# A change to a kernel

A Trainium2 kernel in Tile. Each change is traced through the code before it is run; then its result is given, and at the end why.

## The inputs

From the reference program:

~~~python
D_MODEL = 1024
BATCH = 1
SEQ = 1024
DEPTH = 1
N_M = 4
HD_M = 128
MW = N_M * HD_M
MLSTM_CHUNK = 128
CONV_W = 5
N_A = 4
HD_A = 64
AW = N_A * 2 * HD_A
D_MIX = MW + AW
Q_BLOCK = 128
REL_BUCKETS = 32
REL_MAX_DIST = 128
D_FF = 4 * D_MODEL
EPS = 1e-6
C_QK_M = 0
C_V_M = 2 * MW
C_O_M = 3 * MW
C_G = 4 * MW
C_Q_A = C_G + 4 * N_M
C_K_A = C_Q_A + AW
C_V_A = C_K_A + AW
D_IN = C_V_A + AW
kernel_name = 'hybrid_mlstm_diffattn_block'
_drawn_inputs = setup_inputs
def setup_inputs(seed: int = 0) -> dict:
    key = jax.random.key(seed)
    ks = jax.random.split(key, 20)
    f32 = jnp.float32
    nrm = lambda k, s, sc: jax.random.normal(k, s, f32) * sc
    forget_base = jnp.array([0.0, 1.0, 0.0, 1.0], f32)[:, None] * jnp.linspace(3.0, 6.0, N_M, dtype=f32)[None, :]
    return {
        'x': nrm(ks[0], (BATCH, SEQ, D_MODEL), 1.0),
        'norm1_g': 1.0 + nrm(ks[1], (DEPTH, D_MODEL), 0.02),
        'w_in': nrm(ks[2], (DEPTH, D_MODEL, D_IN), D_MODEL ** -0.5),
        'conv_w': nrm(ks[3], (DEPTH, CONV_W, 2 * MW), CONV_W ** -0.5),
        'conv_b': nrm(ks[4], (DEPTH, 2 * MW), 0.01),
        'gate_b': forget_base[None] + nrm(ks[5], (DEPTH, 4, N_M), 0.1),
        'mlstm_norm_g': 1.0 + nrm(ks[6], (DEPTH, MW), 0.02),
        'q_norm_g': 1.0 + nrm(ks[7], (DEPTH, HD_A), 0.02),
        'k_norm_g': 1.0 + nrm(ks[8], (DEPTH, HD_A), 0.02),
        'lambdas': nrm(ks[9], (DEPTH, 4, HD_A), 0.1),
        'diff_norm_g': 1.0 + nrm(ks[10], (DEPTH, AW), 0.02),
        'rel_bias': nrm(ks[11], (REL_BUCKETS, N_A), 0.5),
        'w_out': nrm(ks[12], (DEPTH, D_MIX, D_MODEL), D_MIX ** -0.5),
        'norm2_g': 1.0 + nrm(ks[13], (DEPTH, D_MODEL), 0.02),
        'w_ff1': nrm(ks[14], (DEPTH, D_MODEL, D_FF), D_MODEL ** -0.5),
        'w_ff2': nrm(ks[15], (DEPTH, D_FF, D_MODEL), D_FF ** -0.5),
    }
def setup_inputs(seed=0):
    import zlib
    import numpy as np
    out = dict(_drawn_inputs(seed))
    spreads = {}
    factors = {'conv_b': 8.0,
     'mlstm_norm_g': 7.942,
     'q_norm_g': 5.437,
     'k_norm_g': 5.831,
     'lambdas': 5.165,
     'diff_norm_g': 5.466,
     'norm2_g': 3.322}
    for name, (base, spread) in spreads.items():
        noise = np.random.default_rng([zlib.crc32(name.encode()), seed]).standard_normal(out[name].shape)
        drawn = base * np.exp(spread * noise) if base else spread * noise
        out[name] = __import__('jax').numpy.asarray(drawn.astype(out[name].dtype))
    for name, factor in factors.items():
        out[name] = (out[name] * factor).astype(out[name].dtype)
    return out
~~~

## The kernel

This version passes the check below. Parts that the changes do not touch are left out, as marked.

~~~python
import math
from contextlib import ExitStack, nullcontext
import concourse.bass as bass
import concourse.tile as tile
from concourse import mybir
from concourse._compat import with_exitstack
from concourse.masks import make_identity
F32 = mybir.dt.float32
F32R = mybir.dt.float32r
AF = mybir.ActivationFunctionType
ALU = mybir.AluOpType
PSUM = bass.MemoryType.PSUM
P = 128
S = 1024
D = 1024
KT = D // P
NC = S // P
NH = 4
HB = 512
EPS = 1e-6
# ... lines 21 to 26 stand in the diff
V_CB = 48
V_MG = 56
V_DG = 60
V_G2 = 64
V_QG = 72
V_KG = 73
V_GI = 74
V_GF = 75
# ... lines 35 to 37 left out
def hybrid_block_kernel(ctx: ExitStack, tc: tile.TileContext, xT, w_v, w_kg, w_c, w_va, w_qa, w_o, w_1, w_2, vec, rel, onehot, outT):
    nc = tc.nc
    const = ctx.enter_context(tc.tile_pool(reuse_waits="tile", name="const", bufs=1))
    m_dram = tc.dram_tile([64, P], F32, name="m_dram")
    sc_dram = tc.dram_tile([64, P], F32, name="sc_dram")
    dec_dram = tc.dram_tile([64, 1], F32, name="dec_dram")
    bt_dram = tc.dram_tile([NH, 2048], F32, name="bt_dram")
    vm_dram = tc.dram_tile([NC, P, 512], F32, name="vm_dram")
    va_dram = tc.dram_tile([NC, P, 512], F32, name="va_dram")
# ... lines 47 to 52 stand in the diff
    ones = const.tile([P, P], F32, name="ones")
    nc.gpsimd.memset(ones, 1.0)
    vecs = const.tile([P, V_N], F32, name="vecs")
    nc.sync.dma_start(vecs[:, 0:V_CW], vec[:, 0:V_CW])
    def vcol(i, n=1):
        return vecs[:, i : i + n]
    cst = const.tile([P, 32], F32, name="cst")
    lnk = cst[:, 0:1]
    nc.gpsimd.memset(lnk, 0.5 * math.log(P))
    one11 = ones[0:1, 0:1]
# ... lines 63 to 69 stand in the diff
        nc.vector.tensor_scalar(dg, vcol(V_DG, 4), math.sqrt(P) * (1.0 - LAM_INIT), None, op0=ALU.mult)
        nc.vector.tensor_scalar(g2, vcol(V_G2, 8), math.sqrt(D), None, op0=ALU.mult)
        nc.vector.tensor_scalar(nqk, vcol(V_QG), vcol(V_KG), -8.0, op0=ALU.mult, op1=ALU.mult)
        for i in range(2):
            l = vcol(V_LM + 128 * i, 64)
            nc.vector.tensor_tensor_reduce(
                l, l, vcol(V_LM + 128 * i + 64, 64), 1.0, 0.0, ALU.mult, ALU.add, lms[:, i : i + 1]
            )
        nc.scalar.activation(lms, lms, AF.Exp)
        nc.vector.tensor_tensor(nlam, lms[:, 1:2], lms[:, 0:1], op=ALU.subtract)
        nc.vector.tensor_scalar(nlam, nlam, -LAM_INIT, None, op0=ALU.add)
# ... lines 81 to 84 left out
    actx = ExitStack()
    apool = actx.enter_context(tc.tile_pool(reuse_waits="tile", name="apool", bufs=1))
    hhi = [apool.tile([P, S], F32R, name=f"hhi{k}") for k in range(KT)]
    hlo = [apool.tile([P, S], F32R, name=f"hlo{k}") for k in range(KT)]
    rb = apool.tile([P, S], F32, name="rb")
    rcol = apool.tile([P, NC], F32, name="rcol")
    def split_tiles(pool, tag, bufs, raw_pool, raw_bufs, lo_eng, name, width=1024):
        raw = raw_pool.tile([P, width], F32, tag="raw", name=f"raw_{name}", bufs=raw_bufs)
        hi = pool.tile([P, width], F32R, tag=f"{tag}h", name=f"hi_{name}", bufs=bufs)
        lo = pool.tile([P, width], F32R, tag=f"{tag}l", name=f"lo_{name}", bufs=bufs)
        def load(src, at, n):
            sl = slice(at, at + n)
            nc.sync.dma_start(raw[:, sl], src[:, sl])
            with issued():
                nc.scalar.activation(hi[:, sl], raw[:, sl], AF.Copy)
            lo_eng.tensor_tensor(lo[:, sl], raw[:, sl], hi[:, sl].bitcast(F32), op=ALU.subtract)
        return hi, lo, load
    def split(pool, src, tag, raw_pool, bufs, raw_bufs, lo_eng, name):
        hi, lo, load = split_tiles(pool, tag, bufs, raw_pool, raw_bufs, lo_eng, name)
        load(src, 0, 1024)
        return hi, lo
    latest = [None]
    copied, earlier = [None], []
    def act(*args, **kw):
        copied[0] = nc.scalar.activation(*args, **kw).ins
    def issued():
        i = earlier[-4] if len(earlier) >= 4 else None
        return tc.issue_after(i) if i is not None else nullcontext()
    loaded = [None]
    def mm3(out, ahi, alo, bhi, blo, start, stop):
        nc.tensor.matmul(out, ahi, bhi, start=start, stop=False)
        nc.tensor.matmul(out, ahi, blo, start=False, stop=False)
        latest[0] = nc.tensor.matmul(out, alo, bhi, start=False, stop=stop).ins
    w2ctx, wctx = ExitStack(), ExitStack()
    wpools = [(w2ctx.enter_context(tc.tile_pool(reuse_waits="tile", name="wpool2", bufs=1)), 2)]
    wpools.append((wctx.enter_context(tc.tile_pool(reuse_waits="tile", name="wpool3", bufs=1)), 3))
    wturn = [0]
    def wstage(name, lo_eng):
        pool, bufs = wpools[0 if len(wpools) == 1 or wturn[0] % 5 < 2 else 1]
        wturn[0] += 1
        return split_tiles(pool, "w", bufs, wpools[0][0], 2, lo_eng, name, 1056)
    def wsplit(src, name, lo_eng=None, n=1024):
        hi, lo, load = wstage(name, lo_eng or nc.gpsimd)
        load(src, 0, n)
        return hi[:, 0:n], lo[:, 0:n]
    gctx = ExitStack()
    gp = gctx.enter_context(tc.tile_pool(reuse_waits="tile", name="gates", bufs=1, side="right"))
    kgctx = ExitStack()
    kgp = kgctx.enter_context(tc.tile_pool(reuse_waits="tile", name="kgp", bufs=1, side="right"))
    sctx = ExitStack()
    stp = sctx.enter_context(tc.tile_pool(reuse_waits="tile", name="start", bufs=2, side="right"))
    with tc.tile_pool(reuse_waits="tile", name="ps0", bufs=8, space=PSUM) as ps0:
        acc = stp.tile([P, S], F32, name="acc", bufs=1)
        pv = [ps0.tile([P, HB], F32, tag="pv", name=f"pv{t}") for t in range(NC)]
        for _ in range(12):
            nc.tensor.matmul(pv[0][:, 0:P], ones, ones, start=True, stop=True)
        for k in range(KT):
            parts = (4, 2)[k] if k < 2 else 1
            n = S // parts
# ... lines 144 to 146 left out
            for i in range(parts):
                sl = slice(i * n, (i + 1) * n)
                if k == 0 and i == 0:
                    wload(w_v[0], 0, HB)
                elif k > 1 and k % 2 == 0:
                    wload(w_v[k // 2], 0, 1024)
                load = nc.sync.dma_start(xt[:, sl], xT[k][:, sl])
                if k == 0 and i == parts - 1:
                    wload(w_v[0], HB, HB)
                nc.scalar.activation(hhi[k][:, sl], xt[:, sl], AF.Copy, scale=vcol(V_G1 + k))
                nc.vector.scalar_tensor_tensor(
                    hlo[k][:, sl], xt[:, sl], vcol(V_G1 + k), hhi[k][:, sl].bitcast(F32), op0=ALU.mult, op1=ALU.subtract
                )
            if k == 0:
                nc.gpsimd.tensor_tensor(acc, xt, xt, op=ALU.mult)
            else:
                sq = stp.tile([P, S], F32, tag="sq", name=f"sq{k}")
                if k < 2:
                    nc.gpsimd.tensor_tensor(sq, xt, xt, op=ALU.mult)
                else:
                    nc.scalar.activation(sq, xt, AF.Square)
                nc.gpsimd.tensor_tensor(acc, acc, sq, op=ALU.add)
            o = (k % 2) * HB
            ops = [(hhi[k], whi), (hlo[k], whi), (hhi[k], wlo)]
            order = [(t, i) for i in range(3) for t in range(NC)] if k == 0 else [(t, i) for t in range(NC) for i in range(3)]
            for t, i in order:
                a, b = ops[i]
                nc.tensor.matmul(
                    pv[t], a[:, t * P : (t + 1) * P], b[:, o : o + HB], start=k == 0 and i == 0, stop=k == KT - 1 and i == 2
# ... lines 176 to 182 left out
        for t in range(NC):
            if t % 2 == 0:
                nc.scalar.activation(vr[t], pv[t], AF.Copy)
            else:
                nc.vector.tensor_copy(vr[t], pv[t])
    mctx = ExitStack()
    psM = mctx.enter_context(tc.tile_pool(reuse_waits="tile", name="psM", bufs=2, space=PSUM))
    psctxA = ExitStack()
    psA = psctxA.enter_context(tc.tile_pool(reuse_waits="tile", name="psA", bufs=2, space=PSUM))
    pending = []
    rate = [1, 1]
    def step():
# ... lines 195 to 197 left out
        with tc.issue_after(latest[0]):
            while n > 0 and pending:
                try:
                    next(pending[0])
# ... lines 202 to 207 left out
    def proj(src, name):
        earlier.append(copied[0])
        whi, wlo = wsplit(src, name)
        p = psA.tile([P, S], F32, tag="pj", name=f"pj_{name}")
        for half in range(2):
            sl = slice(half * HB, (half + 1) * HB)
            for k in range(KT):
                kk = slice(k * P, (k + 1) * P)
                mm3(p[:, sl], whi[:, kk], wlo[:, kk], hhi[k][:, sl], hlo[k][:, sl], k == 0, k == KT - 1)
# ... lines 217 to 219 left out
    def head_norm(pool, src, z, t, name):
        zt = z
# ... lines 222 to 236 left out
    def head_turn(pool, tag, bufs, z, g, is_q):
        dst = q_dram if is_q else k_dram
# ... lines 239 to 241 left out
        for h in range(NH):
# ... lines 243 to 246 left out
            if is_q:
                pr = p.rearrange("p (b t) -> p b t", t=P)[:, :, ::-1]
                zv = zz.rearrange("p i (b t) -> p i b t", t=P)
# ... lines 250 to 264 left out
    def distance_bias():
# ... lines 266 to 272 left out
        for i in range(4):
            sl = slice(i * HB, (i + 1) * HB)
# ... lines 275 to 283 left out
    def first_norms():
        pc = psM.tile([P, HB], F32, tag="sA", name="prc")
# ... lines 286 to 297 left out
    zs = [kgp.tile([P, 4, HB], F32, tag="z", name=f"z{i}", bufs=2) for i in range(2)]
    pkg = {}
    for t in range(NC):
        if t < NC - 1:
# ... lines 302 to 304 left out
            for n, (k, a, j) in enumerate((k, a, j) for k in range(KT) for a in ts for j in range(2)):
                tt = slice(a * P, (a + 1) * P)
                hi, lo = wkg[k // 2]
# ... lines 308 to 339 left out
        nc.scalar.activation(w, w, AF.Exp, scale=-1.0)
# ... lines 341 to 366 left out
        for (rows, _), at in zip(dirs, (P - 1, 0)):
# ... lines 368 to 405 left out
        for (rows, _), at in zip(dirs, (P - 1, 0)):
# ... lines 407 to 417 left out
        for i, (src, dst) in enumerate(((u, ucol), (ws, wcol), (fl, fcol))):
# ... lines 419 to 421 left out
    def row_block(src, name, lo_eng, done):
        w = [wsplit(src[i], f"{name}{i}", lo_eng) for i in range(4)]
        for tp in range(NC // 2):
            p = psA.tile([P, S], F32, tag="pj", name=f"p{name}{tp}")
            last = tp == NC // 2 - 1
            order = [(j, k) for k in range(KT) for j in range(2)] if last else [(j, k) for j in range(2) for k in range(KT)]
# ... lines 428 to 442 left out
    zs.append(kgp.tile([P, 4, HB], F32, tag="z", name="z2", bufs=2))
# ... lines 444 to 454 left out
    mpool = mpctx.enter_context(tc.tile_pool(reuse_waits="tile", name="mpool", bufs=1, side="right"))
# ... lines 456 to 471 left out
    def mlstm(h, q, k):
# ... lines 473 to 476 left out
        idx = lambda d, c: d * 32 + h * 8 + c
        kts = []
        for g in range(2):
# ... lines 480 to 483 left out
            kt = mpool.tile([P, HB], F32, tag="kt", name=f"kt{h}{g}", bufs=2)
# ... lines 485 to 517 left out
        for g in range(2):
# ... lines 519 to 538 left out
            for i in range(4):
                sl = slice((4 * g + i) * P, (4 * g + i + 1) * P)
# ... lines 541 to 550 left out
        for g in range(2):
            e, qs = es[g]
            to = mpool.tile([P, 4, 2, 129], F32, tag="to", name=f"to{h}{g}", bufs=2)
            for i in range(4):
                c = 4 * g + i
                sl = slice(i * P, (i + 1) * P)
# ... lines 557 to 580 left out
            nc.gpsimd.tensor_tensor(hf, hf, nd[:, 12:16][:, :, None].to_broadcast([P, 4, P]), op=ALU.mult)
            tos.append(to)
            yield
        turns.append(mlstm_turn(h, tos))
    def mlstm_turn(h, tos):
        for g in range(2):
# ... lines 587 to 590 left out
            mf = mpool.tile([P, HB], F32, tag="kt", name=f"mf{h}{g}", bufs=2)
            act(mf, po, AF.Copy, scale=mg[:, h : h + 1])
# ... lines 593 to 595 left out
    for h in range(NH):
        q = conv(h, "q")
        k = conv(4 + h, "k")
        pending.append(mlstm(h, q, k))
    def va_done(t, p):
        vt = z1[:, t % 4]
        nc.scalar.activation(vt, p, AF.Copy, scale=rcol[:, t : t + 1])
# ... lines 603 to 605 left out
    pending.append(turns.pop())
    drain()
    mpctx.close()
    gctx.close()
    psctxA.close()
    mctx.close()
    wctx.close()
    wpools.pop()
    bctx = ExitStack()
    tpool = bctx.enter_context(tc.tile_pool(reuse_waits="tile", name="tpool", bufs=1, side="right"))
    mix = [[None] * KT for _ in range(2)]
    mix[0][NH:] = [tpool.tile([P, 2, HB], F32R, name=f"mix0{NH + h}") for h in range(NH)]
    spctx = ExitStack()
    spool = spctx.enter_context(tc.tile_pool(reuse_waits="tile", name="spool", bufs=1))
    psctx = ExitStack()
    psB = psctx.enter_context(tc.tile_pool(reuse_waits="tile", name="psB", bufs=1, space=PSUM))
    for tag, bufs in (("pl", 2), ("pav", 1), ("pw", 1)):
        psB.tile([P, S if tag == "pl" else HB], F32, tag=tag, name=f"{tag}_first", bufs=bufs)
    def output_gates():
        for h in range(NH):
            whi, wlo = wsplit(w_c[8 + h], f"o{h}", nc.vector if h < 2 else nc.gpsimd)
            for g in range(2):
                sl = slice(g * HB, (g + 1) * HB)
                p = psB.tile([P, HB], F32, tag="pw", name=f"po{h}{g}")
                for k in range(KT):
                    kt = slice(k * P, (k + 1) * P)
                    mm3(p, whi[:, kt], wlo[:, kt], hhi[k][:, sl], hlo[k][:, sl], k == 0, k == KT - 1)
# ... lines 633 to 637 left out
                nc.vector.tensor_tensor(so, p, rb[:, sl], op=ALU.mult)
                nc.scalar.activation(so, so, AF.Tanh, scale=0.5)
                nc.vector.scalar_tensor_tensor(so, so, 1.0, mf, op0=ALU.add, op1=ALU.mult)
                mm = spool.tile([P, 2, HB], F32R, tag="mm", name=f"mm{h}{g}")
                nc.scalar.activation(mm[:, 0], so, AF.Copy)
                nc.gpsimd.tensor_tensor(mm[:, 1], so, mm[:, 0].bitcast(F32), op=ALU.subtract)
# ... lines 644 to 648 left out
    for half in range(2):
        for h in range(NH):
            head = Item()
            for qi in range(4):
                it = Item()
                it.h, it.half, it.qi, it.qb, it.head = h, half, qi, 4 * half + qi, head
                items.append(it)
    def att_load(it):
        h, half, hd = it.h, it.half, it.head
# ... lines 658 to 666 left out
        first = h * 2048 + 128 * (4 - 4 * half)
        nc.sync.dma_start(hd.toe, bass.AP(tensor=bt_dram.tensor, offset=bt_dram.offset + first, ap=[[1, P], [1, NTOE]]))
        hd.v = tpool.tile([P, NC, P], F32, tag="v", name=f"v{half}{h}", bufs=2)
        nc.sync.dma_start(hd.v, va_dram[:, :, h * P : (h + 1) * P].rearrange("c p v -> p c v"))
    def att_logits(it):
# ... lines 672 to 674 left out
        for m in range(2):
            pl = psB.tile([P, S], F32, tag="pl", name=f"pl{qb}{h}{m}", bufs=2)
            for i in range(2):
                for kh in range(2):
                    sl = slice(kh * HB, (kh + 1) * HB)
                    nc.tensor.matmul(
                        pl[:, sl], hd.q[:, m, i, qi * P : (qi + 1) * P], hd.kk[:, m, sl], start=i == 0, stop=i == 1
# ... lines 682 to 684 left out
            nc.vector.tensor_tensor_reduce(
                lt, pl, hd.toe[:, off : off + S], 1.0, 3.0e38, ALU.add, ALU.min, sm[:, m : m + 1]
            )
            nc.scalar.activation(lt, lt, AF.Exp, bias=sm[:, m : m + 1], scale=-1.0, accum_out=sm[:, 2 + m : 3 + m])
            it.l.append(lt)
    def att_values(it):
        h, qb, sm = it.h, it.qb, it.sm
        s0, s1, rc = sm[:, 2:3], sm[:, 3:4], sm[:, 4:5]
        nc.vector.reciprocal(rc, s1)
        nc.vector.tensor_scalar(rc, rc, s0, nlam, op0=ALU.mult, op1=ALU.mult)
        a = it.l[0]
        nc.vector.scalar_tensor_tensor(a, it.l[1], rc, a, op0=ALU.mult, op1=ALU.add)
        ats = []
        for j2 in range(2):
            pa = psB.tile([P, HB], F32, tag="pa", name=f"pa{qb}{h}{j2}", bufs=2)
            for j in range(4):
                nc.tensor.transpose(pa[:, j * P : (j + 1) * P], a[:, (4 * j2 + j) * P : (4 * j2 + j + 1) * P], ident)
            at = tpool.tile([P, HB], F32, tag="at", name=f"at{qb}{h}{j2}", bufs=2)
            if j2 == 0:
                nc.vector.tensor_copy(at, pa)
            else:
                nc.scalar.activation(at, pa, AF.Copy)
            ats.append(at)
        pav = psB.tile([P, HB], F32, tag="pav", name=f"pav{qb}{h}")
        for c in range(NC):
            at = ats[c // 4][:, (c % 4) * P : (c % 4 + 1) * P]
            nc.tensor.matmul(pav[:, 0:P], at, it.head.v[:, c], start=c == 0, stop=c == NC - 1)
        it.on = tpool.tile([P, P], F32, tag="on", name=f"on{qb}{h}", bufs=6)
        nc.scalar.activation(it.on, pav[:, 0:P], AF.Square, accum_out=sm[:, 5:6])
        nc.gpsimd.tensor_scalar(sm[:, 6:7], s0, s0, P * EPS, op0=ALU.mult, op1=ALU.mult)
        nc.gpsimd.tensor_tensor(sm[:, 7:8], sm[:, 5:6], sm[:, 6:7], op=ALU.add)
        rsqrt(sm[:, 7:8], sm[:, 7:8], 1)
        nc.vector.tensor_scalar(it.on, pav[:, 0:P], sm[:, 7:8], None, op0=ALU.mult)
    def att_turn(items):
        h, half = items[0].h, items[0].half
        po = psB.tile([P, HB], F32, tag="pav", name=f"pt{half}{h}")
        for it in items:
            nc.tensor.transpose(po[:, it.qi * P : (it.qi + 1) * P], it.on, ident)
        pr = po.rearrange("p (b t) -> p b t", t=P)[:, :, ::-1]
        mv = mix[half][NH + h].rearrange("p i (b t) -> p i b t", t=P)
        nc.scalar.activation(mv[:, 0], pr, AF.Copy, scale=dg[:, h : h + 1])
# ... lines 726 to 733 stand in the diff
            nc.gpsimd.dma_start(mix[half][h], mx_dram[h][half])
    r2, acc = {}, {}
    def out_product(half, psum):
        sl = slice(half * HB, (half + 1) * HB)
        acc[half] = opool.tile([P, HB], F32, tag="yacc", name=f"yacc{half}")
        order = (0, 1, 2, 3, 4, 5, 6, 7) if half == 0 else (4, 5, 6, 0, 1, 2, 3, 7)
        ps, ws = {}, {}
        def load(n):
            if n < KT:
                ws[n] = split(opool, w_o[n], "wo", opool, 3, 2, nc.gpsimd if half == 0 else nc.vector, f"wo{half}{n}")
                if half == 0:
                    nc.sync.dma_start(y[half][n], xT[n][:, sl])
        def part(n, first, end):
            if first == 0:
# ... lines 748 to 751 left out
                ps[n] = psum(n)
            (whi, wlo), p = ws[n], ps[n]
            for j in range(first, end):
                k = order[j]
                kt = slice(k * P, (k + 1) * P)
                mm3(p, whi[:, kt], wlo[:, kt], mix[half][k][:, 0], mix[half][k][:, 1], j == 0, j == KT - 1)
# ... lines 758 to 761 left out
        else:
            part(0, 0, KT - 1)
            part(1, 0, KT // 2)
            yield
            part(1, KT // 2, KT - 1)
        for n in range(KT):
            if half == 1 and n < 2:
                part(n, KT - 1, KT)
            else:
                part(n, 0, KT // 2)
                yield
                part(n, KT // 2, KT)
            p = ps[n]
            yt = y[half][n]
            if half == 1:
                nc.sync.dma_start(yt, xT[n][:, sl])
            nc.vector.tensor_tensor(yt, p, yt, op=ALU.add)
            if n == 0:
                nc.scalar.activation(acc[half], yt, AF.Square)
            else:
# ... lines 782 to 809 stand in the diff
    for _ in range(5):
        step()
    rate[0] = 0.8
    for n in range(34):
        if n < 32:
            att_logits(items[n])
        if n % 4 == 1 and n + 3 < 32:
            with tc.issue_after(loaded[0]):
                att_load(items[n + 3])
        if n % 4 == 2 and n > 2:
            att_turn(items[n - 6 : n - 2])
        if n == 14:
            drain()
            spctx.close()
# ... lines 824 to 830 stand in the diff
            load_mix(0)
            work = out_product(0, lambda n: psB.tile([P, HB], F32, tag="pw", name=f"pw0{n}"))
            next(work)
        if n == 17:
            rate[0] = 1
            pending.append(work)
        step()
        if n > 1:
            att_values(items[n - 2])
# ... lines 840 to 909 stand in the diff
    o = np.zeros((32, 2048), np.float32)
    for i in range(2047):
        d = i - 1023
        n = sum(abs(d) >= f for f in first)
        o[n + (16 if d > 0 else 0), i] = -1.0
    return o
def kernel(x, norm1_g, w_in, conv_w, conv_b, gate_b, mlstm_norm_g, q_norm_g, k_norm_g, lambdas,
           diff_norm_g, rel_bias, w_out, norm2_g, w_ff1, w_ff2):
    import numpy as np
    import concourse.bacc as bacc
    from concourse.bass_utils import run_bass_kernel_spmd
    w = np.asarray(w_in)[0]
    def ctile(m):
        n = m.shape[1] // P
        return np.ascontiguousarray(m.reshape(-1, P, n, P).transpose(2, 1, 0, 3)).reshape(n, P, -1)
    def block(m):
        return np.ascontiguousarray(m.reshape(4, 2, P, 512).transpose(0, 2, 1, 3)).reshape(4, P, 1024)
# ... lines 927 to 944 left out
    ins = {
        "xT": np.ascontiguousarray(np.asarray(x)[0].T).reshape(KT, P, S),
        "w_v": block(w[:, 1024:1536]),
        "w_kg": kg.reshape(4, P, 1056),
        "w_c": ctile(cols),
        "w_va": block(w[:, 3088:3600]),
        "w_qa": block(w[:, 2064:2576]),
        "w_o": ctile(np.asarray(w_out)[0]),
        "w_1": ctile(np.asarray(w_ff1)[0]),
        "w_2": np.ascontiguousarray(np.asarray(w_ff2)[0]).reshape(N_FF, P, 1024),
        "vec": vec,
# ... lines 956 to 962 stand in the diff
        args.append(nc.dram_tensor(f"in_{name}_dram", a.shape, mybir.dt.from_np(a.dtype), kind="ExternalInput").ap())
    out = nc.dram_tensor("out_0_dram", (KT, P, S), F32, kind="ExternalOutput").ap()
    with tile.TileContext(nc) as tc:
        hybrid_block_kernel(tc, *args, out)
    r = run_bass_kernel_spmd(nc, [arrays], core_ids=[0])
    got = r.results[0]["out_0_dram"]
    return np.ascontiguousarray(np.asarray(got).reshape(D, S).T).reshape(1, S, D)
~~~

## The check

Each version is built for the chip and then run in the instruction-level simulator with its race detector on. The run must end, and the outputs must be finite and agree with the reference within bounds. A version can fail by a data race, a semaphore race, a deadlock, NaN or inf, wrong values, a read of memory that it has not written, or a refusal by the build. The simulator fills memory that was never written with NaN and refuses most reads of bytes that still belong to an earlier tile. Tile gives a tile its slot at its first write; tiles of one tag take their slots in the order in which the code first writes them, while other ready work may be reordered; a deadlock over slots is found when the kernel is built. The race detector takes semaphore waits and drains, with what follows from them, as order. Queue order serves between TensorE's matmuls and transposes, except in the row-tile case below; on another engine it does not order a compute instruction's write after an earlier compute instruction's read, whatever the distance. It also counts as data races, when nothing orders them, two engines on one PSUM bank and 32-partition quadrant, reads included; two matmuls from different row tiles of one tiling mode into one bank and quadrant; and two Pool instructions in which different Q7 cores both read or both write the same 16 partitions, the cores being counted from each operand's start partition. A wait on an engine's compute instruction covers its earlier compute instructions. Most reads of SBUF or PSUM bytes last written under another tensor's name are refused, padding included.

## Change 1, to the kernel above

~~~diff
--- before.py
+++ after.py
@@ -21,6 +21,8 @@
 LAM_INIT = 0.8 - 0.6 * math.exp(-0.3 * 0)
 BIG = 1e30
 N_FF = 32
+N_PAIR = N_FF // 2
+N_FIRST = 6
 NTOE = 1408
 V_G1 = 0
 V_CW = 8
@@ -47,6 +49,9 @@
     k_dram = [[tc.dram_tile([2, 64, 2, HB], F32, name=f"k_dram{h}{g}") for g in range(2)] for h in range(NH)]
     q_dram = [[tc.dram_tile([64, 2, 2, HB], F32, name=f"q_dram{h}{g}") for g in range(2)] for h in range(NH)]
     mf_dram = [[tc.dram_tile([P, HB], F32, name=f"mf_dram{h}{g}") for g in range(2)] for h in range(NH)]
+    y_dram = [[tc.dram_tile([P, HB], F32, name=f"y_dram{l}{n}") for n in range(KT)] for l in range(2)]
+    x_dram = [tc.dram_tile([P, HB], F32, name=f"x_dram{c}") for c in range(N_FIRST)]
+    g_dram = [[tc.dram_tile([2, P, HB], F32, name=f"g_dram{i}_{j}") for j in range(N_PAIR // 2)] for i in range(7)]
     mx_dram = [[tc.dram_tile([P, 2, HB], F32, name=f"mx_dram{h}{g}") for g in range(2)] for h in range(NH)]
     ident = const.tile([P, P], F32, name="ident")
     make_identity(nc, ident)
@@ -63,7 +68,7 @@
     mhalf = const.tile([P, 16], F32, name="mhalf")
     nc.gpsimd.memset(mhalf, -0.5)
     def rsqrt(out, x, n):
-        nc.gpsimd.tensor_tensor(out, x, mhalf[:, 0:n], op=ALU.pow)
+        return nc.gpsimd.tensor_tensor(out, x, mhalf[:, 0:n], op=ALU.pow)
     mg, dg, g2, nqk, lms, nlam = (cst[:, a:b] for a, b in ((4, 8), (8, 12), (12, 20), (20, 21), (22, 24), (24, 25)))
     def parameters():
         nc.vector.tensor_scalar(mg, vcol(V_MG, 4), 0.5 * math.sqrt(P), None, op0=ALU.mult)
@@ -726,8 +731,6 @@
         nc.vector.scalar_tensor_tensor(
             mv[:, 1], pr, dg[:, h : h + 1], mv[:, 0].bitcast(F32), op0=ALU.mult, op1=ALU.subtract
         )
-    uhi = [[None] * KT for _ in range(2)]
-    ulo = [[None] * KT for _ in range(2)]
     def load_mix(half):
         for h in range(NH):
             mix[half][h] = opool.tile([P, 2, HB], F32R, tag=f"mix{h}", name=f"mix{half}{h}")
@@ -782,28 +785,21 @@
                 sq = opool.tile([P, HB], F32, tag="ysq", name=f"ysq{half}{n}", bufs=1)
                 nc.scalar.activation(sq, yt, AF.Square)
                 nc.vector.tensor_tensor(acc[half], acc[half], sq, op=ALU.add)
-            if half == 1:
-                second_norm(half, n)
+            nc.scalar.dma_start(y_dram[half][n], yt)
             yield
     def row_norms(half):
-        pc = psF.tile([P, HB], F32, tag="pf", name=f"pr2{half}", bufs=3)
+        pc = psF.tile([P, HB], F32, tag="q2", name=f"pr2{half}")
         for t in range(4):
             nc.tensor.matmul(pc[:, t : t + 1], acc[half][:, t * P : (t + 1) * P], ones[:, 0:1], start=True, stop=True)
-        rc = opool.tile([P, 4], F32, name=f"rc2{half}")
+        rc = mpool2.tile([P, 4], F32, tag="rc", name=f"rc2{half}")
         nc.vector.tensor_scalar(rc, pc[:, 0:4], D * EPS, None, op0=ALU.add)
         rsqrt(rc, rc, 4)
         yield
-        p = psF.tile([P, HB], F32, tag="pf", name=f"pb2{half}", bufs=3)
+        p = psF.tile([P, HB], F32, tag="q3", name=f"pb2{half}")
         for t in range(4):
             nc.tensor.matmul(p[:, t * P : (t + 1) * P], rc[:, t : t + 1].to_broadcast([P, P]), ident, start=True, stop=True)
-        r2[half] = upool.tile([P, HB], F32, name=f"r2{half}")
+        r2[half] = mpool2.tile([P, HB], F32, tag=("v", "w")[half], name=f"r2{half}")
         nc.vector.tensor_copy(r2[half], p)
-    def second_norm(half, n):
-        hi = uhi[half][n] = upool.tile([P, HB], F32R, name=f"uhi{half}{n}")
-        lo = ulo[half][n] = upool.tile([P, HB], F32R, name=f"ulo{half}{n}")
-        g = g2[:, n : n + 1]
-        nc.scalar.activation(hi, y[half][n], AF.Copy, scale=g)
-        nc.vector.scalar_tensor_tensor(lo, y[half][n], g, hi.bitcast(F32), op0=ALU.mult, op1=ALU.subtract)
     att_load(items[0])
     pending.append(output_gates())
     rate[0] = 1
@@ -824,7 +820,8 @@
             w2ctx.close()
             actx.close()
             ypool = ctx.enter_context(tc.tile_pool(reuse_waits="tile", name="ypool", bufs=1))
-            y = [[ypool.tile([P, HB], F32, name=f"y0_{n}") for n in range(KT)]]
+            yq = [[ypool.tile([P, 2, HB], F32, tag=f"y0_{j}", name=f"y0_{j}") for j in range(KT // 2)]]
+            y = [[yq[0][n // 2][:, n % 2] for n in range(KT)]]
             cctx = ExitStack()
             opool = cctx.enter_context(tc.tile_pool(reuse_waits="tile", name="opool", bufs=1))
             mix[1][NH:] = [opool.tile([P, 2, HB], F32R, name=f"mix1{NH + h}") for h in range(NH)]
@@ -840,70 +837,424 @@
     drain()
     load_mix(1)
     def psum1(n):
-        tag, bufs = (("pw", 1), ("pa", 2))[n] if n < 2 else ("pf", 3)
-        return (psB if n < 2 else psF).tile([P, HB], F32, tag=tag, name=f"pw1{n}", bufs=bufs)
+        if n < 2:
+            return psB.tile([P, HB], F32, tag=("pw", "pa")[n], name=f"pw1{n}", bufs=n + 1)
+        return psF.tile([P, HB], F32, tag=f"q{4 + n % 4}", name=f"pw1{n}")
     work = out_product(1, psum1)
     next(work)
     att_turn(items[28:32])
     bctx.close()
-    upool = ctx.enter_context(tc.tile_pool(reuse_waits="tile", name="upool", bufs=1, side="right"))
-    y.append([upool.tile([P, HB], F32, name=f"y1_{n}") for n in range(KT)])
+    mctx2, fctx = ExitStack(), ExitStack()
+    mpool2 = mctx2.enter_context(tc.tile_pool(reuse_waits="tile", name="mpool2", bufs=1, side="right"))
+    y1pool = mctx2.enter_context(tc.tile_pool(reuse_waits="tile", name="y1pool", bufs=1, side="right"))
+    xctx = ExitStack()
+    xpool = xctx.enter_context(tc.tile_pool(reuse_waits="tile", name="xpool", bufs=1, side="right"))
+    yq.append([y1pool.tile([P, 2, HB], F32, tag=f"y1_{j}", name=f"y1_{j}") for j in range(KT // 2)])
+    y.append([yq[1][n // 2][:, n % 2] for n in range(KT)])
+    def parts(pool, name, shape, tag=None, bufs=1):
+        return [pool.tile(shape, F32R, tag=f"{tag or name}{x}", name=f"{name}{x}", bufs=bufs) for x in "hl"]
+    def cut_hi(dst, src, idx=slice(None)):
+        nc.scalar.activation(dst[0][idx], src, AF.Copy)
+    def cut_lo(dst, src, idx=slice(None)):
+        nc.vector.tensor_tensor(dst[1][idx], src, dst[0][idx].bitcast(F32), op=ALU.subtract)
+    def cut(*args):
+        cut_hi(*args)
+        cut_lo(*args)
+    xf = {i: parts(xpool, f"x{i}", [P, 4, HB]) for i in (1, 2)}
+    wa = [parts(mpool2, f"wa{i}", [P, 2, HB]) for i in range(2)]
+    wb, we = (parts(mpool2, n, [P, 2, HB]) for n in ("wb", "we"))
+    wd = [parts(mpool2, f"wd{i}", [P, HB]) for i in range(2)]
+    raw_e, raw_o = {}, {}
+    def load_e(c, again=False):
+        raw_e[c] = mpool2.tile([P, 2, HB], F32, tag="re", name=f"re{c}{'b' if again else ''}", bufs=2)
+        nc.sync.dma_start(raw_e[c].rearrange("p a b -> p (a b)"), w_1[2 * c])
+    def load_o(c):
+        if c % 2 == 0:
+            raw_o[c] = mpool2.tile([P, 2, HB], F32, tag="ro", name=f"ro{c}")
+        else:
+            raw_o[c] = ypool.tile([P, 2, HB], F32, tag="y0_0", name=f"ro{c}")
+        nc.sync.dma_start(raw_o[c].rearrange("p a b -> p (a b)"), w_1[2 * c + 1])
+    def w_a(c):
+        return (*wa, wb, we)[c] if c < 4 else wa[c % 2]
+    def normed(l, j):
+        for n in (2 * j, 2 * j + 1):
+            nc.vector.scalar_tensor_tensor(y[l][n], y[l][n], g2[:, n : n + 1], r2[l], op0=ALU.mult, op1=ALU.mult)
+    def block(k, l):
+        return [yq[l][2 * k], yq[l][2 * k + 1]]
+    def x_part(i, src, j):
+        return xf[i], src[j], (slice(None), slice(2 * j, 2 * j + 2))
+    load_e(0)
+    load_e(1)
     next(work)
     psctx.close()
     psF = ctx.enter_context(tc.tile_pool(reuse_waits="tile", name="psF", bufs=1, space=PSUM))
+    norms = row_norms(0)
+    next(norms)
     for n, _ in enumerate(work):
         if n == 1:
-            norms = row_norms(0)
-            next(norms)
-        if n == 3:
             next(norms, None)
-        if n < 4:
-            second_norm(0, 2 * n)
-            second_norm(0, 2 * n + 1)
-    w1s, ffs = {}, {}
-    def ff_in(f, half, between=None):
-        if f not in w1s:
-            w1s[f] = split(upool, w_1[f], "w1", upool, 2, 2, nc.gpsimd, f"w1_{f}")
-        w1h, w1l = w1s[f]
-        p = psF.tile([P, HB], F32, tag="pf", name=f"pf{f}{half}", bufs=3)
-        for k in range(KT):
+        if 2 <= n < 6:
+            j = n - 2
+            normed(0, j)
+            cut(*x_part(1 + j // 2, block(j // 2, 0), j % 2))
+        if 5 <= n < 9:
+            cut(w_a(n - 5), raw_e[n - 5])
+            if n < 7:
+                load_e(n - 3)
+    cctx.close()
+    x2pool = fctx.enter_context(tc.tile_pool(reuse_waits="tile", name="x2pool", bufs=1))
+    xf |= {i: parts(x2pool, f"x{i}", [P, 4, HB]) for i in (3, 6, 5, 7, 4)}
+    order = ctx.enter_context(ExitStack())
+    order.enter_context(tc.manual_schedule())
+    table = []
+    def when(t, f, *args):
+        table.append((t, len(table), f, args))
+    bank = {}
+    def product(p, wf, wi, i, start, stop):
+        for k in range(4):
             kt = slice(k * P, (k + 1) * P)
-            mm3(p, w1h[:, kt], w1l[:, kt], uhi[half][k], ulo[half][k], k == 0, k == KT - 1)
-            if between is not None and k == KT // 2 - 1:
-                next(between, None)
-        return p
-    def ff_square(p, f, half):
-        r = upool.tile([P, HB], F32, tag="r", name=f"r{f}{half}", bufs=2)
-        nc.vector.scalar_tensor_tensor(r, p, 0.0, r2[half], op0=ALU.max, op1=ALU.mult)
-        sh = fpool.tile([P, HB], F32R, tag="sh", name=f"sh{f}{half}", bufs=6)
-        sl = fpool.tile([P, HB], F32R, tag="sl", name=f"sl{f}{half}", bufs=6)
-        s = upool.tile([P, HB], F32, tag="s", name=f"s{f}{half}", bufs=2)
-        nc.gpsimd.tensor_tensor(s, r, r, op=ALU.mult)
-        nc.scalar.activation(sh, s, AF.Copy)
-        nc.vector.tensor_tensor(sl, s, sh.bitcast(F32), op=ALU.subtract)
-        ffs[f, half] = sh, sl
+            wh, wl = (x[wi][:, kt] for x in wf)
+            xh, xl = (x[:, k] for x in xf[i])
+            go = start and k == 0
+            nc.tensor.matmul(p, wh, xh, start=go, stop=False, skip_group_check=True)
+            nc.tensor.matmul(p, wh, xl, start=False, stop=False, skip_group_check=True)
+            nc.tensor.matmul(p, wl, xh, start=False, stop=stop and k == 3, skip_group_check=True)
+    def psum(c, x):
+        q = 4 * (c % 2) + x
+        if x == 0 and c < N_FIRST:
+            q = (0, 1, 4, 5, 6, 7)[c]
+        bank[c, x] = psF.tile([P, HB], F32, tag=f"q{q}", name=f"m{c}_{x}")
+        return bank[c, x]
+    at = lambda i: (slice(None), i)
+    ops = {
+        1: lambda c: product(psum(c, 0), w_a(c), at(0), 1, True, True),
+        2: lambda c: product(bank[c, 0], w_a(c), at(1), 2, False, True),
+        6: lambda c: product(psum(c, 1), wb, at(0), 6, True, True),
+        5: lambda c: product(psum(c, 2), we, at(1), 5, True, True),
+        7: lambda c: product(psum(c, 3), we, at(0), 7, True, True),
+        3: lambda c: product(bank[c, 2], wb, at(1), 3, False, True),
+        4: lambda c: product(bank[c, 3], wd[c % 2], at(slice(None)), 4, False, True),
+    }
+    ends_at, begin = {}, {}
+    for c in range(N_FIRST):
+        when(max(2 * c - 1, 0), ops[1], c)
+        ends_at[1, c] = max(2 * c, 1)
+        t = min(2 * c + 2, 2 * N_FIRST - 1)
+        when(t, ops[2], c)
+        ends_at[2, c] = t + 1
+    t = 2 * N_FIRST
+    for c in range(N_PAIR):
+        begin[c] = t
+        for i in (6, 5, 7, 3, 4) if c < N_FIRST else (1, 6, 5, 7, 2, 3, 4):
+            when(t, ops[i], c)
+            t += 1
+            ends_at[i, c] = t
+    begin[N_PAIR] = T2 = t
+    t1, tv, tw, sq1, sq2, gs1, gs2 = {}, {}, {}, {}, {}, {}, {}
+    sub, add = ALU.subtract, ALU.add
+    def mlp_tile(tag, c, bufs=1):
+        return mpool2.tile([P, HB], F32, tag=tag, name=f"{tag}_{c}", bufs=bufs)
+    def store(i, c, src):
+        nc.sync.dma_start(g_dram[i - 1][c // 2][c % 2], src)
+    def relu2(t, src=None):
+        nc.scalar.activation(t, t if src is None else src, AF.Relu)
+        nc.scalar.activation(t, t, AF.Square)
+    def keep1(c):
+        t1[c] = mlp_tile("x1", c, 2)
+        nc.scalar.activation(t1[c], bank[c, 0], AF.Copy)
+    def first_sq1(c):
+        sq1[c] = mlp_tile("v", f"s{c}")[:, None]
+        relu2(sq1[c][:, 0], bank[c, 0])
+    def new_sq1(c):
+        sq1[c] = y1pool.tile([P, 2, HB], F32, tag="y1_0", name=f"sq1_{c}")
+    def s11(c):
+        new_sq1(c)
+        relu2(sq1[c][:, 0], bank[c, 0])
+    def again_x1(c):
+        t1[c] = mlp_tile("x1", f"b{c}", 2)
+        nc.sync.dma_start(t1[c], x_dram[c])
+    def again_s11(c):
+        new_sq1(c)
+        nc.sync.dma_start(sq1[c][:, 0], g_dram[0][c // 2][c % 2])
+    def make_v(c):
+        tv[c] = mlp_tile("v", c)
+        nc.vector.tensor_tensor(tv[c], bank[c, 1], t1[c], op=sub)
+    def make_w(c):
+        tw[c] = mlp_tile("w", c)
+        nc.vector.tensor_tensor(tw[c], tv[c], bank[c, 2], op=sub)
+    def c22(c):
+        sq2[c] = y1pool.tile([P, 2, HB], F32, tag="y1_1", name=f"sq2_{c}")
+        nc.vector.tensor_tensor(sq2[c][:, 1], tw[c], bank[c, 3], op=sub)
+    def c12(c):
+        nc.vector.tensor_tensor(sq1[c][:, 1], bank[c, 2], tv[c], op=sub)
+    def c21(c):
+        nc.vector.tensor_tensor(sq2[c][:, 0], tv[c], bank[c, 3], op=sub)
+    def sums1(c):
+        gs1[c] = y1pool.tile([P, 2, HB], F32, tag="y1_2", name=f"gs1_{c}")
+        nc.vector.tensor_tensor(gs1[c][:, 0], sq2[c][:, 1], sq1[c][:, 1], op=sub)
+        nc.vector.tensor_tensor(gs1[c][:, 1], sq1[c][:, 0], sq1[c][:, 1], op=sub)
+    def sums2(c):
+        gs2[c] = y1pool.tile([P, 2, HB], F32, tag="y1_3", name=f"gs2_{c}")
+        nc.vector.tensor_tensor(gs2[c][:, 0], sq2[c][:, 1], gs1[c][:, 1], op=add)
+    def sums3(c):
+        nc.vector.tensor_tensor(gs2[c][:, 1], gs2[c][:, 0], sq2[c][:, 0], op=sub)
+    for c in range(N_PAIR):
+        e = {i: ends_at[i, c] + 0.01 for i in ops}
+        when(e[1], keep1, c)
+        if c < N_FIRST:
+            when(e[1] + 0.6, lambda c: nc.sync.dma_start(x_dram[c], t1[c]), c)
+            when(e[2], first_sq1, c)
+            when(e[2] + 0.9, lambda c: store(1, c, sq1[c][:, 0]), c)
+            when(begin[c] - (0.6 if c > 0 else 2), again_x1, c)
+            when(begin[c] + 1.2, again_s11, c)
+        else:
+            when(e[2], s11, c)
+            when(e[2] + 0.9, lambda c: store(1, c, sq1[c][:, 0]), c)
+        when(e[6], make_v, c)
+        when(e[5], make_w, c)
+        when(e[7], c22, c)
+        when(e[7] + 0.3, lambda c: relu2(sq2[c][:, 1]), c)
+        when(e[7] + 1.1, lambda c: store(3, c, sq2[c][:, 1]), c)
+        when(e[3], c12, c)
+        when(e[3] + 0.3, lambda c: relu2(sq1[c][:, 1]), c)
+        when(e[4], c21, c)
+        when(e[4] + 0.3, lambda c: relu2(sq2[c][:, 0]), c)
+        when(e[4] + 0.28, sums1, c)
+        when(e[4] + 0.8, sums2, c)
+        when(e[4] + 1.3 if c + 1 < N_FIRST else e[4] + 1.4, sums3, c)
+        for d, i, f in ((0.9, 7, lambda c: gs1[c][:, 0]), (0.95, 5, lambda c: gs1[c][:, 1]), (1.0, 2, lambda c: sq2[c][:, 0]),
+                        (1.3, 6, lambda c: gs2[c][:, 0]), (1.9, 4, lambda c: gs2[c][:, 1])):
+            when(e[4] + d, lambda c, i, f: store(i, c, f(c)), c, i, f)
+    def sum_s(c):
+        nc.vector.tensor_tensor(raw_o[c][:, 1], raw_o[c][:, 0], raw_o[c][:, 1], op=add)
+    def sum_7(c):
+        nc.vector.tensor_tensor(raw_o[c][:, 0], raw_o[c][:, 0], raw_e[c][:, 0], op=add)
+    def sum_u(c):
+        nc.vector.tensor_tensor(raw_e[c][:, 0], raw_e[c][:, 0], raw_o[c][:, 1], op=add)
+    def sum_3(c):
+        nc.vector.tensor_tensor(raw_e[c][:, 1], raw_e[c][:, 1], raw_e[c][:, 0], op=add)
+    parts_of = {
+        "a": lambda c: (w_a(c), raw_e[c]),
+        "d": lambda c: (wd[c % 2], raw_o[c][:, 1]),
+        "u": lambda c: (wb, raw_e[c][:, 0], at(0)),
+        "3": lambda c: (wb, raw_e[c][:, 1], at(1)),
+        "e": lambda c: (we, raw_o[c]),
+    }
+    def when_cut(hi, lo, x, c):
+        when(hi, lambda: cut_hi(*parts_of[x](c)))
+        when(lo, lambda: cut_lo(*parts_of[x](c)))
+    def when_sum(t, f, c):
+        when(t, f, c)
+    for n in range(1, N_PAIR):
+        b = begin[n - 1]
+        if n == 1:
+            when_cut(b + 2.2, b + 2.45, "d", n)
+            when(b + 2.5, sum_s, n)
+            when(b + 2.6, sum_7, n)
+            when(b + 3.1, sum_u, n)
+            when_cut(b + 3.45, b + 4.3, "u", n)
+            when(b + 4.4, sum_3, n)
+            when_cut(b + 3.8, b + 5.35, "e", n)
+            when_cut(b + 5.4, b + 5.9, "3", n)
+        elif n <= N_FIRST:
+            when_cut(b + 0.9, b + 1.55, "d", n)
+            when(b + 1.6, sum_s, n)
+            when(b + 2.3, sum_7, n)
+            when(b + 2.31, sum_u, n)
+            when_cut(b + 2.55, b + 2.8, "u", n)
+            when(b + 3.3, sum_3, n)
+            when_cut(b + 2.9, b + 3.55, "e", n)
+            when_cut(b + 4.02, b + 4.25, "3", n)
+        else:
+            when_cut(b + 2.5, b + 3.3, "d", n)
+            when(b + 3.35, sum_s, n)
+            when(b + 4.3, sum_7, n)
+            when(b + 4.35, sum_u, n)
+            when(b + 4.4, sum_3, n)
+            when_cut(b + 5.3, b + 5.6, "e", n)
+            when_cut(b + 5.8, b + 6.2, "u", n)
+            when_cut(b + 7.5, b + 8.1, "3", n)
+        if n >= N_FIRST:
+            when_cut(b + 1.5, b + 2.1, "a", n)
+        if n + 2 < N_PAIR:
+            when(begin[n] + (0.95 if n == 1 else -0.4 if n <= N_FIRST else 1.2), load_e, n + 2, n + 2 < N_FIRST)
+            when(begin[n] + (0.95 if n == 1 else -0.8), load_o, n + 2)
+    b11, b21, b12, b22 = block(0, 0), block(1, 0), block(0, 1), block(1, 1)
+    def diff(out, a, b, op, j):
+        nc.vector.tensor_tensor(out[j], a[j], b[j], op=op)
     norms = row_norms(1)
-    first = [ff_in(0, 0, norms)]
-    next(norms, None)
-    first.append(ff_in(1, 0))
-    cctx.close()
-    fpool = ctx.enter_context(tc.tile_pool(reuse_waits="tile", name="fpool", bufs=1))
-    for ch in range(N_FF // 2):
-        w2s = [split(fpool, w_2[2 * ch + i], "w2", fpool, 4, 3, nc.vector if ch == 0 else nc.gpsimd, f"w2_{2 * ch + i}") for i in range(2)]
-        for half in range(2):
-            for i in range(2):
-                f = 2 * ch + i
-                p = first[i] if ch == 0 and half == 0 else ff_in(f, half)
-                ff_square(p, f, half)
-        for half in range(2):
-            for n in range(KT):
-                nn = slice(n * P, (n + 1) * P)
-                p = psF.tile([P, HB], F32, tag="p2", name=f"p2{ch}{half}{n}", bufs=5)
-                for i in range(2):
-                    mm3(p, w2s[i][0][:, nn], w2s[i][1][:, nn], *ffs[2 * ch + i, half], i == 0, i == 1)
-                nc.vector.tensor_tensor(y[half][n], p, y[half][n], op=ALU.add)
-                if ch == N_FF // 2 - 1:
-                    nc.sync.dma_start(outT[n][:, half * HB : (half + 1) * HB], y[half][n])
+    when(1.0, next, norms)
+    when(2.0, next, norms, None)
+    for j, t in enumerate((2.4, 3.6, 4.1, 4.6)):
+        when(t, normed, 1, j)
+    when(0.1, load_e, 4)
+    when(0.2, load_o, 0)
+    when_cut(3.0, 3.2, "a", 4)
+    when(3.1, load_e, 5)
+    when_cut(5.0, 5.15, "a", 5)
+    when(5.0, load_e, 0, True)
+    when(7.0, load_e, 1, True)
+    def when_x(hi, lo, i, src, j):
+        when(hi, lambda: cut_hi(*x_part(i, src, j)))
+        when(lo, lambda: cut_lo(*x_part(i, src, j)))
+    for j in range(2):
+        d = 0.45 * j
+        when(5.6 + d, diff, b11, b11, b12, sub, j)
+        when_x(5.1 + d, 6.5 + d, 3, b22, j)
+        when(7.4 + d, diff, b12, b22, b12, sub, j)
+        when(8.3 + d, diff, b22, b22, b11, add, j)
+        when_x(8.9 + d, 9.2 + d, 6, b22, j)
+        when_x(6.9 + d, 10.95 + d, 5, b11, j)
+        when_x(9.9 + d, 12.9 + d, 7, b12, j)
+        when(14.02 + 2 * d, diff, b21, b22, b21, sub, j)
+        when_x(14.3 + 2 * d, 14.5 + 2 * d, 4, b21, j)
+    when_cut(8.2, 10.05, "d", 0)
+    when(10.1, sum_s, 0)
+    when(10.2, sum_7, 0)
+    when(10.3, sum_u, 0)
+    when_cut(10.5, 10.9, "u", 0)
+    when_cut(10.95, 11.8, "e", 0)
+    when(12.3, sum_3, 0)
+    when_cut(12.4, 12.7, "3", 0)
+    when(11.4, load_o, 1)
+    when(12.5, load_o, 2)
+    when(13.2, load_e, 2, True)
+    NJ = N_PAIR // 2
+    steps = [(i, j) for i in (1, 6, 2, 5, 7, 3, 4) for j in range(NJ)]
+    step_at = {ij: T2 + 2 * s for s, ij in enumerate(steps)}
+    za, zs, zd, zt = [None] * NJ, [None] * NJ, [None] * NJ, {}
+    zpools = {}
+    def open_za():
+        xctx.close()
+        zpools["a"] = mctx2.enter_context(tc.tile_pool(reuse_waits="tile", name="zapool", bufs=1, side="right"))
+    def open_z():
+        fctx.close()
+        zpools["z"] = ctx.enter_context(tc.tile_pool(reuse_waits="tile", name="zpool", bufs=1))
+    when(ends_at[2, N_PAIR - 1], open_za)
+    when(T2, open_z)
+    def z_tile(name, tag, bufs=1, pool="z"):
+        return zpools[pool].tile([P, 2, HB], F32, tag=tag, name=name, bufs=bufs)
+    def z_load(t, j, row, col):
+        f = 4 * j + col
+        nc.sync.dma_start(t, w_2[f : f + 3 : 2, :, row * HB : (row + 1) * HB].rearrange("c p n -> p c n"))
+        return t
+    def load_za(j):
+        za[j] = z_load(z_tile(f"za{j}", f"za{j}", pool="a"), j, 0, 0)
+    def load_zs(j):
+        zs[j] = z_load(z_tile(f"zs{j}", f"zs{j}"), j, 1, 0)
+    def load_zd(j):
+        zd[j] = z_load(z_tile(f"zd{j}", f"zd{j}"), j, 1, 1)
+    def load_zt(i, j):
+        zt[i, j] = z_load(z_tile(f"zt{i}_{j}", "zt", 3), j, 0, 1)
+    def z_add(t, a, b):
+        nc.vector.tensor_tensor(t[0], a[0], b[0], op=add)
+    def z_seven(j):
+        zt[7, j] = z_tile(f"zt7_{j}", "zt", 3)
+        nc.vector.tensor_tensor(zt[7, j], za[j], zd[j], op=sub)
+    zsum = {
+        6: lambda j: nc.vector.tensor_tensor(za[j], za[j], zs[j], op=add),
+        3: lambda j: nc.vector.tensor_tensor(zt[3, j], zt[3, j], za[j], op=add),
+        7: z_seven,
+    }
+    zsrc = {1: lambda j: za[j], 6: lambda j: za[j], 5: lambda j: zs[j], 4: lambda j: zd[j]}
+    graw = {}
+    def fetch(s):
+        i, j = steps[s]
+        graw[s] = ypool.tile([P, 2, HB], F32, tag=f"y0_{(s + 1) % 4}", name=f"g{i}_{j}")
+        nc.sync.dma_start(graw[s], g_dram[i - 1][j].rearrange("c p t -> p c t"))
+    def g_part(s):
+        return (wb, we)[s % 2], graw[s]
+    def z_part(s):
+        i, j = steps[s]
+        return wa[s % 2], zsrc[i](j) if i in zsrc else zt[i, j]
+    banks = {}
+    def z_step(s):
+        i, j = steps[s]
+        x = 4 * (i in (6, 5, 3))
+        if i in (1, 6, 5, 7) and j == 0:
+            for n in range(4):
+                banks[x + n] = psF.tile([P, HB], F32, tag=f"q{x + n}", name=f"z{i}_{n}")
+        loop = [(b, n) for b in range(2) for n in range(4)]
+        if j == NJ - 1:
+            loop = [(b, n) for n in range(4) for b in range(2)]
+        for b, n in loop:
+            p = banks[x + n]
+            nn = slice(n * P, (n + 1) * P)
+            wh, wl = (t[:, b, nn] for t in z_part(s)[0])
+            gh, gl = (t[:, b] for t in g_part(s)[0])
+            go = i in (1, 6, 5, 7) and j == 0 and b == 0
+            end = j == NJ - 1 and b == 1
+            nc.tensor.matmul(p, wh, gh, start=go, stop=False, skip_group_check=True)
+            nc.tensor.matmul(p, wh, gl, start=False, stop=False, skip_group_check=True)
+            nc.tensor.matmul(p, wl, gh, start=False, stop=end, skip_group_check=True)
+    res = {}
+    def y1_half(n, name):
+        return y1pool.tile([P, HB], F32, tag=name, name=name)
+    def residual(k, l, n):
+        res[k, l, n] = zpools["z"].tile([P, HB], F32, tag="res", name=f"res{k}{l}_{n}", bufs=4)
+        nc.sync.dma_start(res[k, l, n], y_dram[l][4 * k + n])
+    def out(k, l, n, src):
+        nc.sync.dma_start(outT[4 * k + n][:, l * HB : (l + 1) * HB], src)
+    zx, zv = {}, {}
+    def room(d, n, name, tag):
+        if n % 2 == 0:
+            t = y1pool.tile([P, 2, HB], F32, tag=f"y1_{tag + n // 2}", name=f"{name}{n}")
+            d[n], d[n + 1] = t[:, 0], t[:, 1]
+    def finish(i, n):
+        if i == 1:
+            room(zx, n, "zx", 0)
+            nc.scalar.activation(zx[n], banks[n], AF.Copy)
+        elif i == 6:
+            room(zv, n, "zv", 2)
+            nc.vector.tensor_tensor(zv[n], banks[4 + n], zx[n], op=sub)
+        elif i == 2:
+            r = res[0, 0, n]
+            nc.vector.tensor_tensor(r, banks[n], r, op=add)
+        elif i == 5:
+            nc.vector.tensor_tensor(zx[n], zv[n], banks[4 + n], op=sub)
+            nc.gpsimd.tensor_tensor(zx[n], zx[n], res[1, 1, n], op=add)
+        elif i == 7:
+            nc.vector.tensor_tensor(zx[n], zx[n], banks[n], op=sub)
+            nc.gpsimd.tensor_tensor(res[0, 1, n], res[0, 1, n], zv[n], op=sub)
+        elif i == 3:
+            r = res[0, 1, n]
+            nc.vector.tensor_tensor(r, banks[4 + n], r, op=add)
+        else:
+            nc.vector.tensor_tensor(zv[n], zv[n], banks[n], op=sub)
+    stored = {2: (0, 0, lambda n: res[0, 0, n]), 7: (1, 1, lambda n: zx[n]), 3: (0, 1, lambda n: res[0, 1, n]), 4: (1, 0, lambda n: zv[n])}
+    wanted = {2: (0, 0, 0), 5: (1, 1, 2), 7: (0, 1, 2), 4: (1, 0, 2)}
+    for s, (i, j) in enumerate(steps):
+        t = T2 + 2 * s
+        b = t - 2 if s > 0 else t - 1
+        when(t, z_step, s)
+        when(b + 0.05, lambda s: cut_hi(*g_part(s)), s)
+        if i in zsum:
+            when(b + 0.05, zsum[i], j)
+        when(b + 0.5, lambda s: cut_lo(*g_part(s)), s)
+        when(b + 0.55, lambda s: cut_hi(*z_part(s)), s)
+        when(b + 1.0, lambda s: cut_lo(*z_part(s)), s)
+        when(max(t - 6.5 - 0.5 * (s < 8), T2 - 1.95 + 0.02 * s), fetch, s)
+        if i == 1:
+            when(max(t - 6.4, T2 - 1.94 + 0.02 * s), load_za, j)
+            when(T2 + 2 * j + 3.2, load_zs, j)
+            when(T2 + 2 * j + 8.2, load_zd, j)
+        if i == 6:
+            when(b - 0.6, lambda j: nc.vector.tensor_tensor(zs[j], zs[j], zd[j], op=add), j)
+        if i in (2, 3):
+            when(t - 6.4, load_zt, i, j)
+        if i in wanted and 0 <= j - wanted[i][2] < 4:
+            when(t + 0.2, residual, *wanted[i][:2], j - wanted[i][2])
+        if i == 4 and 3 <= j < 7:
+            when(t + 0.3, lambda n: nc.gpsimd.tensor_tensor(zv[n], zv[n], res[1, 0, n], op=add), j - 3)
+        if j == NJ - 1:
+            for n in range(4):
+                f = t + 2.01 + 1.5 + 2 * n if i != 4 else t + 0.5 * (n + 1) + 0.01
+                when(f, finish, i, n)
+                if i in stored:
+                    when(f + 0.3, lambda k, l, src, n: out(k, l, n, src(n)), *stored[i], n)
+    for _, _, f, args in sorted(table, key=lambda x: x[:2]):
+        f(*args)
+    mctx2.close()
 def _onehot():
     import numpy as np
     first = [1, 2, 3, 4, 5, 6, 7, 8, 12, 16, 23, 32, 46, 64, 91]
@@ -956,7 +1307,7 @@
         "rel": np.ascontiguousarray(rel_bias),
         "onehot": _onehot(),
     }
-    nc = bacc.Bacc("TRN2", target_bir_lowering=False, num_devices=1)
+    nc = bacc.Bacc("TRN2", target_bir_lowering=False, num_devices=1, dynamic_dma_scratch_size=8192)
     arrays, args = {}, []
     for name, a in ins.items():
         arrays[f"in_{name}_dram"] = a
~~~

### Trace

1. Hunks in order.
   - Constants `N_PAIR`=16 and `N_FIRST`=6.
   - DRAM tiles `y_dram`, `x_dram` and `g_dram` (7×8, each [2,P,512]).
   - `rsqrt` returns its instruction. `uhi`/`ulo` and `second_norm` go. `out_product` stores each `yt` to `y_dram` from the ACT queue.
   - `row_norms` uses psF tags q2/q3 and `mpool2` tags rc, v, w.
   - `y` becomes halves of `yq` tiles, tags y0_j and y1_j.
   - The tail is replaced: pools `mpool2`, `y1pool`, `xpool`, `x2pool`, `zapool`, `zpool`, a timed table under `manual_schedule`, and a seven-product scheme for both MLP matrices.
   - The DMA scratch is set to 8192.

2. Algebra of the first matrix. Call the weight blocks A11, A12 (`raw_e` halves) and A21, A22 (`raw_o` halves). The sums give S=A21+A22, A11+A21, u=A11+S and A12+u. The x side gives b11=B11−B12, b12=B22−B12, b22=B22+B11−B12=T and b21=T−B21. With odd rows negated this is Winograd's form. `make_v` = m6−m1 = −U. `c22` = v−m5−m7, `c12` = m5+m3−v and `c21` = v−m7−m4. All three signs agree, and C11=m1+m2.

3. Second matrix. `sums1` stores G22−G12 (i=7) and G11−G12 (5), `sums2` stores T (6), and `sums3` stores T−G21 (4). `zs+=zd`, then `za+=zs` gives u; `z_seven` = u−A22 = A11+A21; `zt3+=za` gives A12+u. `finish` repeats step 2 with the residuals added: zx+res11, res01−zv+banks, zv+res10−banks. For j=7, `f : f + 3 : 2` takes 29 and 31 of 32, in range.

4. PSUM. Are partial sums read safely while accumulation continues? m1 is kept at e1, then product 2 runs with start=False. m5 is read by `make_w` before product 3 adds, and m7 by `c22` before product 4. The Trainium skill's PSUM page lets a synchronised mid-group read stand, and here only `first_mm` clears bits, over its own bank. Each q tag is its own bank, with one group open in it at a time. First-phase banks (0,1,4,5,6,7): q1 holds c=1 until `first_sq1(1)` at 5.01 and is reused at 12; q6/q7 (c=4,5) are read at 11.01/12.01 and reused at 13 or later. Second phase: z5 starts at T2+48 after finish(6), which ends near T2+39.5; z7 starts at 64 after finish(2) at 55.5; product 3 adds at 80 after 71.5; product 4 adds at 96 after 87.5. No group is cut.

5. Slots under a fixed order: could a first write precede the old tile's last read?
   - `re`: the reload of 0 at 5.0 follows the cut of 4 at 3.2. The reload of 2 at 13.2 follows "3" of 0 at 12.7. The reload of 3 at 17.95 follows 17.9. The reload of 4 at 21.6 follows 21.25. For n=7, begin+1.2 follows begin+1.1.
   - `ro`/y0_0: load 1 at 11.4 follows 10.95; load 3 at 17.95 follows 17.35; load 2 at 12.5 follows 11.8.
   - x1 (two slots): again0 at 10, keep5 at 10.01, again1 at 16.4 after 13.01 and 10.61.
   - v: the last first-phase store is at 12.91, `make_v(0)` at 13.01.

6. y1 tags. y1_0 (b12[0]) is last read at 12.9 and rewritten at 13.2. y1_1 is last read at 13.35 and rewritten at 15.01. y1_2 is read at 14.02 and y1_3 at 14.92; they are rewritten at 17.29 and 17.81. Afterwards `again_s11(c+1)` at begin+1.2 follows `sums1` at begin+0.29. These close.

7. Weight parts. wa0 is recut at 3.0 after product 2 of c=0 at 2, and wa1 at 5.0 after 4. wb[0] is recut at 10.5 after 6, we at 10.95 after 8. In a middle pair (n=3, b=begin[2]), "u" at b+2.55 follows product 6 at b, "e" at b+2.9 follows 7 at b+2, and "3" at b+4.02 follows 3 at b+3. In the last pair (n=15), "e" at b+5.3 follows b+3 and "3" at b+7.5 follows b+5. "a" (lo b+2.1) reads `raw_e` before `sum_u` at b+4.35.

8. x parts are needed at 12 (x6, lo 9.65), 13 (x5, 11.4), 14 (x7, 13.35), 15 (x3, 7.0) and 16 (x4, 15.4). `normed(1)` ends at 4.6, before x3 begins at 5.1. Every part is written before its first read.

9. `zt`, 3 slots, is the tightest. First writes: zt7_5 72.05, zt3_0 73.6, zt7_6 74.05, zt3_1 75.6, zt7_7 76.05, zt3_2 77.6. zt3_0 lives until 79. With strict rotation zt7_7 would take the slot of zt3_0 and hang. Slots, however, come from a free pool: at 76.05 zt7_6 has been freed (last read 75.0), so a slot is free. At 77.6 zt7_7 is done (77.0), and at 79.6 zt3_0 is done. This closes on the free-pool rule.

10. `res`, 4 slots: 52.2 follows the store at 49.81, 68.2 follows 65.51, 74.2 follows 71.51 and 100.2 follows 97.81. `graw`: `fetch` at t−6.5 follows the cut at t−9.5. The fetch of s=3 into y0_0 at T2−1 follows the last `raw_o[15]` read. The `res[1,0]` adds at 102.3 and later follow their loads.

11. Pools. `cctx.close()` now precedes `row_norms(1)`, which reads `acc[1]` of `opool` at 1.0. Could `x2pool` overwrite it? Its first write is x3 at 5.1, and a release depends on every accessor, so a write onto the bytes of `acc[1]` waits. `xctx` closes at T2−2, after product 2 of c=15 at T2−3. `fctx` closes at T2, after product 4 at T2−1. `load_za` at T2−1.94 follows `open_za`.

12. `acc[1]` is first written before `row_norms(0)` reads `acc[0]` in code order, under one `yacc` slot. That region is outside the manual schedule. The norm matmuls need only `acc[0]` and a bank freed independently of `acc[1]`, so they can be scheduled ahead of the blocked write.

13. Space, per partition. `mpool2` without `rc`: 32768+8192+8192+4096+4096+4096=61440. `y1pool` 16384, `xpool` 32768, `ypool` 16384, `x2pool` 81920: 208896. Later `zapool` 32768 replaces `xpool`, and `zpool` is 32768+32768+12288+8192=86016, making 212992. Constants add roughly 3 to 4 KB. 224 KiB less 8192 is 221184, so it fits; the scratch cut is what makes room.

14. Operands. Each VectorE instruction has at most one PSUM input. The new GpSimd adds touch SBUF only. F32R parts are written by ACT and VectorE as F32R. `y_dram` is stored before `normed` changes `y`, with the WAR wait generated. `x_dram` and `g_dram` rows are all stored before they are fetched.

15. Weighing: no certain fault was met. The riskiest new access is the first write of `zt7_7` while `zt3_0` and `zt3_1` live; the cut of `zt7_6` at 75.0 frees its slot. Next is `acc[1]` after its pool closes, closed by `when(1.0, next, norms)` standing before the x3 cut at 5.1. The forecast is a pass, with residual risk in slot handling.

Verdict before the run: it passes the check (chance of passing: 77 in 100).

### Result

The version passed the check.

## Why change 1 passed

A near version deadlocked:

~~~text
DeadlockException: Deadlock detected!
Tile re1b_6189 (needed by I-6190, InstDMACopy from kernel.py::870) is waiting for a slot of tag 're' of pool 'mpool2' (bufs=2); all of that tag's slots are held by re0b_6147, re2_5871.
Tile v_s3_6230 (needed by I-6231, InstActivation from kernel.py::960) is waiting for a slot of tag 'v' of pool 'mpool2' (bufs=1); all of that tag's slots are held by v_s2_6191.
If the tiles on a line above must be live at the same time, raise bufs= for their tag or give some of them another tag.
  line 1316, in kernel: with tile.TileContext(nc) as tc:
~~~

From that version to this one:

~~~diff
--- before.py
+++ after.py
@@ -1077,9 +1077,7 @@
         if n >= N_FIRST:
             when_cut(b + 1.5, b + 2.1, "a", n)
-        if n + 1 < N_PAIR:
-            free = begin[n] + (1.2 if n > N_FIRST else 0.9 if n == 1 else 0)
-            if n > 1:
-                when(free, load_e, n + 1, n + 1 < N_FIRST)
-            when(begin[n] - (2 if n > 2 else 0), load_o, n + 1)
+        if n + 2 < N_PAIR:
+            when(begin[n] + (0.95 if n == 1 else -0.4 if n <= N_FIRST else 1.2), load_e, n + 2, n + 2 < N_FIRST)
+            when(begin[n] + (0.95 if n == 1 else -0.8), load_o, n + 2)
     b11, b21, b12, b22 = block(0, 0), block(1, 0), block(0, 1), block(1, 1)
     def diff(out, a, b, op, j):
@@ -1120,4 +1118,6 @@
     when_cut(12.4, 12.7, "3", 0)
     when(11.4, load_o, 1)
+    when(12.5, load_o, 2)
+    when(13.2, load_e, 2, True)
     NJ = N_PAIR // 2
     steps = [(i, j) for i in (1, 6, 2, 5, 7, 3, 4) for j in range(NJ)]
~~~

It holds because each `re` tile gets its first write only when one of two slots can be freed without that write. The deciding place is pair 2. Its early tile from `load_e(n-3)` is last used by `cut(w_a(n-5), raw_e[n-5])`, and `when(13.2, load_e, 2, True)` makes a new tile before pair 2's sums. That load follows the last read of re0b, the "3" cut at 12.7; re1b keeps the other slot until 17.9, and pair 3 loads at 17.95.

The near version omitted this. Its loop guarded the load with `if n > 1`, so its first reload there was pair 3, and `raw_e[2]` stayed the early tile, read by pair 2's later sums. The message says so: the slots are held by re0b_6147 and re2_5871 while re1b_6189 waits. The load at 7.0 blocks the sync queue. Likely the `v_s2` store at 7.91 stands behind it, so `first_sq1(3)` cannot write v_s3. ACT then stops before the cuts that would release re0b.

The deciding rule is that a slot is held until its tile's last access, which fits the holders that the message names. That a waiting write holds up its queue in this hand-ordered schedule is inferred from the two waiting tiles. Tile found this while building.

On a chip. No chip run of this version is shown, and a pass in the simulator leaves that open.

The trace in hindsight. The forecast was right. Step 5 decided it: "The reload of 2 at 13.2 follows "3" of 0 at 12.7" recounts correctly, though it does not say that dropping this reload would keep the early tile live.

Step 8 is false in one number: "x3, 7.0"; the low cut is 6.5 + 0.45 = 6.95, still before 15.

Step 9's free-pool rule agrees with the message: re4, re5 and re0b passed through one slot while re2 kept the other. Its `zt` counts recount correctly. Step 12 rested on a guess about scheduling, which the pass bears out for this build. Step 13's constants rest on left-out lines (`V_N`); its pool sums recount to 208896 and 212992, and the build found room.

To carry over. When a hand-ordered schedule reloads tiles of a tag with few slots, list every index that is reloaded and check that none is skipped, since a skipped one keeps its early tile live until its last later read and can block the queue of a waiting load.
